# A change to a kernel

A Trainium2 kernel in Tile. Each change is traced through the code before it is run; then its result is given, and at the end why.

## The inputs

From the reference program:

~~~python
D_MODEL = 2048
BATCH = 1
SEQ = 256
DEPTH = 1
N_META = 16
BLOCK_Q = 128
ATT_HEAD_DIM = 64
ATT_V_DIM = 2 * ATT_HEAD_DIM
ATT_WIDTH = D_MODEL // 2
N_ATT_HEADS = ATT_WIDTH // ATT_V_DIM
CONV_WIDTH = D_MODEL // 2
CONV_K = 3
N_BRANCH = 2
QK_WIDTH = N_ATT_HEADS * 2 * ATT_HEAD_DIM
IN_WIDTH = 3 * QK_WIDTH + 3 * CONV_WIDTH
D_FF = ((8 * D_MODEL // 3 + 255) // 256) * 256
RMS_EPS = 1e-6
NEG_INF = -1e30
kernel_name = "hybrid_diffattn_shortconv_macaron"
_drawn_inputs = setup_inputs
def setup_inputs(seed: int = 0) -> dict:
    key = jax.random.key(seed)
    ks = jax.random.split(key, 24)
    D, F = D_MODEL, D_FF
    def nrm(k, shape, scale):
        return jax.random.normal(k, shape, jnp.float32) * scale
    def gain(k, shape):
        return 1.0 + 0.02 * jax.random.normal(k, shape, jnp.float32)
    return {
        "x": nrm(ks[0], (BATCH, SEQ, D), 1.0),
        "meta_tokens": nrm(ks[1], (N_META, D), 1.0),
        "norm_ffn1": gain(ks[2], (DEPTH, D)),
        "ffn1_w_gu": nrm(ks[3], (DEPTH, D, 2 * F), D ** -0.5),
        "ffn1_w_down": nrm(ks[4], (DEPTH, F, D), F ** -0.5),
        "norm_mix": gain(ks[5], (DEPTH, D)),
        "w_in": nrm(ks[6], (DEPTH, D, IN_WIDTH), D ** -0.5),
        "conv_w": nrm(ks[7], (DEPTH, CONV_K, CONV_WIDTH), CONV_K ** -0.5),
        "lambda_q1": nrm(ks[8], (DEPTH, ATT_HEAD_DIM), 0.1),
        "lambda_k1": nrm(ks[9], (DEPTH, ATT_HEAD_DIM), 0.1),
        "lambda_q2": nrm(ks[10], (DEPTH, ATT_HEAD_DIM), 0.1),
        "lambda_k2": nrm(ks[11], (DEPTH, ATT_HEAD_DIM), 0.1),
        "subln": gain(ks[12], (DEPTH, ATT_V_DIM)),
        "w_branch": nrm(ks[13], (DEPTH, N_BRANCH, ATT_WIDTH, D), ATT_WIDTH ** -0.5),
        "w_gate": nrm(ks[14], (DEPTH, D, N_BRANCH * D), D ** -0.5),
        "w_out": nrm(ks[15], (DEPTH, D, D), D ** -0.5),
        "norm_ffn2": gain(ks[16], (DEPTH, D)),
        "ffn2_w_gu": nrm(ks[17], (DEPTH, D, 2 * F), D ** -0.5),
        "ffn2_w_down": nrm(ks[18], (DEPTH, F, D), F ** -0.5),
        "norm_final": gain(ks[19], (D,)),
    }
def setup_inputs(seed=0):
    import zlib
    import numpy as np
    out = dict(_drawn_inputs(seed))
    spreads = {}
    factors = {'norm_ffn1': 5.104,
     'norm_mix': 2.727,
     'lambda_k1': 8.0,
     'lambda_q2': 8.0,
     'subln': 8.0,
     'norm_ffn2': 8.0,
     'norm_final': 2.911}
    for name, (base, spread) in spreads.items():
        noise = np.random.default_rng([zlib.crc32(name.encode()), seed]).standard_normal(out[name].shape)
        drawn = base * np.exp(spread * noise) if base else spread * noise
        out[name] = __import__('jax').numpy.asarray(drawn.astype(out[name].dtype))
    for name, factor in factors.items():
        out[name] = (out[name] * factor).astype(out[name].dtype)
    return out
~~~

## The kernel

This version passes the check below. Parts that the changes do not touch are left out, as marked.

~~~python
import math
from contextlib import ExitStack
import concourse.bass as bass
import concourse.tile as tile
from concourse import mybir
from concourse._compat import with_exitstack
from concourse.masks import make_identity
F32 = mybir.dt.float32
F32R = mybir.dt.float32r
AF = mybir.ActivationFunctionType
ALU = mybir.AluOpType
AX = mybir.AxisListType
P = 128
D = 2048
SEQ = 256
NMETA = 16
T = SEQ + NMETA
F = 5632
DC = D // P
GC = 4
GW = GC * P
W2 = D // 2
NH = 8
HD = 64
EPS = 1e-6
NEG = -1e30
LAM_INIT = 0.8 - 0.6 * math.exp(-0.3 * 0)
KB = 2
W_BUFS = 3
SCRATCH = 4096
N_EV = 8
ST_BUFS = 4
LB = 2
N_ACT = 26
EVICT_AT = 1
WARM = 6
HOLD = 3
LATER_AT = (4, 5)
MIXED = "DDDSDSDS"
SHORT = "DDDSDS"
@with_exitstack
def decoder_layer(ctx: ExitStack, tc: tile.TileContext, t, out):
    nc = tc.nc
    const = ctx.enter_context(tc.tile_pool(name="const", bufs=1))
    wpool = ctx.enter_context(tc.tile_pool(name="w", bufs=W_BUFS))
    apool = ctx.enter_context(tc.tile_pool(name="a", bufs=N_ACT))
    tmp = ctx.enter_context(tc.tile_pool(name="tmp", bufs=2))
    psum = ctx.enter_context(tc.tile_pool(name="ps", bufs=8, space=bass.MemoryType.PSUM))
    def bank(name):
        return psum.tile([P, 512], F32, tag="acc", name=name)
    def wide(shape, name):
        return tmp.tile(shape, F32, tag="wide", bufs=3, name=name)
    def ev(shape, name):
        return tmp.tile(shape, F32, tag="ev", bufs=N_EV, name=name)
    ident = const.tile([P, P], F32, name="ident")
    make_identity(nc, ident)
    warm = bank("warm")
    for _ in range(WARM):
        nc.tensor.matmul(warm[:, :P], ident, ident, start=True, stop=True)
    grow = const.tile([DC, P], F32, name="grow")
    nc.scalar.dma_start(out=grow, in_=t["norm_ffn1"][0].rearrange("(c p) -> c p", p=P))
    x = t["x"][0]
    xm = [apool.tile([NMETA, W2], F32, tag="act", name=f"xm{q}") for q in range(2)]
    xin = [[apool.tile([P, W2], F32, tag="act", name=f"xin{q}{i}") for i in range(2)] for q in range(2)]
    def load_x(k):
        q, cs = k // 2, slice(k % 2 * GW, (k % 2 + 1) * GW)
        for i in range(2):
            nc.sync.dma_start(out=xin[q][i][:, cs], in_=x[i * P : (i + 1) * P, k * GW : (k + 1) * GW])
    load_x(0)
    for q in range(2):
        nc.scalar.dma_start(out=xm[q], in_=t["meta_tokens"][:, q * W2 : (q + 1) * W2])
    NV = 2 * DC + 3 * NH + 1
    vrows = const.tile([NV, P], F32, name="vrows")
    G_MIX, G_FFN2, G_CONV, G_SUB = 0, DC, 2 * DC, NV - 1
    def load_gain(g0, src):
        nc.gpsimd.dma_start(out=vrows[g0 : g0 + DC, :], in_=src.rearrange("(c p) -> c p", p=P))
    load_gain(G_MIX, t["norm_mix"][0])
    load_gain(G_FFN2, t["norm_ffn2"][0])
# ... lines 79 to 82 left out
    lamv = const.tile([P, 4, HD], F32, name="lamv")
    for i, n in enumerate(("lambda_q1", "lambda_k1", "lambda_q2", "lambda_k2")):
        nc.gpsimd.dma_start(out=lamv[:, i, :], in_=t[n][0:1, :].to_broadcast([P, HD]))
    ones = const.tile([P, P], F32, name="ones")
    nc.vector.memset(ones, 1.0)
    mask = const.tile([P, T], F32, name="mask")
# ... lines 89 to 100 left out
    gain1 = const.tile([P, DC], F32, name="gain1")
    nc.vector.tensor_copy(gain1, gp[:, :DC])
    vec = const.tile([P, NV], F32, name="vec")
    def col(i):
        return vec[:, i : i + 1]
    lam = const.tile([P, 1], F32, name="lam")
    subg = const.tile([P, 1], F32, name="subg")
    def make_vec():
        vp = bank("vp")
        nc.tensor.transpose(vp[:, :NV], vrows, ident[:NV, :NV])
        nc.vector.tensor_copy(vec, vp[:, :NV])
    def make_lam():
        lprod = tmp.tile([P, 2, HD], F32, tag="lprod", bufs=1, name="lprod")
        nc.vector.tensor_mul(lprod, lamv[:, 0:4:2, :], lamv[:, 1:4:2, :])
        ldot = const.tile([P, 2], F32, name="ldot")
        nc.vector.tensor_reduce(out=ldot, in_=lprod, axis=AX.X, op=ALU.add)
        lexp = const.tile([P, 2], F32, name="lexp")
        nc.scalar.activation(lexp, ldot, AF.Exp)
        nc.vector.tensor_sub(lam, lexp[:, 0:1], lexp[:, 1:2])
        nc.vector.tensor_scalar_add(lam, lam, LAM_INIT)
        nc.vector.tensor_scalar_mul(subg, col(G_SUB), 1.0 - LAM_INIT)
    sF = [apool.tile([P, GC, T], F32, tag="act", name=f"s{g}") for g in range(DC // GC)]
    def s(c, t0, t1=T):
        return sF[c // GC][:, c % GC, t0:t1]
    class Act:
        def __init__(self, name, chunks, width):
            self.width = width
            self.tiles = [
                apool.tile([P, 2, 2, width], F32R, tag="act", name=f"{name}{g}") for g in range(chunks // 2)
            ]
        def both(self, c, t0, t1):
            return self.tiles[c // 2][:, c % 2, :, t0:t1]
        def part(self, c, lo, t0, t1):
            return self.tiles[c // 2][:, c % 2, lo, t0:t1]
    def split(act, g, src):
        for k in range(2):
            tl, f = act.tiles[2 * g + k], src[:, 2 * k : 2 * k + 2, :]
            nc.scalar.copy(out=tl[:, :, 0, :], in_=f)
            nc.vector.tensor_sub(tl[:, :, 1, :], f, tl[:, :, 0, :].bitcast(F32))
    def gain_split(h, c, gain):
        w = h.width
        hi, lo = h.part(c, 0, 0, w), h.part(c, 1, 0, w)
        a = nc.scalar.mul(hi, s(c, T - w), gain)
        b = nc.vector.scalar_tensor_tensor(
            out=lo, in0=s(c, T - w), scalar=gain, in1=hi.bitcast(F32), op0=ALU.mult, op1=ALU.subtract
        )
        return a.ins, b.ins
    class Norm:
        def __init__(self, n0, name):
            self.n0, self.name, self.ssq = n0, name, None
        def add(self, c):
            first = self.ssq is None
            if first:
                self.ssq = tmp.tile([P, T], F32, tag="ssq", name="ssq")
            sq = self.ssq if first else tmp.tile([P, T], F32, tag="sq", name="sq")
            nc.scalar.activation(sq[:, self.n0 :], s(c, self.n0), AF.Square)
            if not first:
                self.last = nc.vector.tensor_add(self.ssq[:, self.n0 :], self.ssq[:, self.n0 :], sq[:, self.n0 :])
        def end(self):
            n0 = self.n0
            ps = bank("ssq_ps")
            nc.tensor.matmul(ps[:, n0:T], ones, self.ssq[:, n0:], start=True, stop=True)
            ms = tmp.tile([P, T], F32, tag="ms", bufs=1, name="ms")
            nc.vector.tensor_scalar(ms[:, n0:], ps[:, n0:T], 1.0 / D, EPS, op0=ALU.mult, op1=ALU.add)
            self.rstd = tmp.tile([P, T], F32, tag="rstd", name="rstd")
            rsqrt(self.rstd[:, n0:], ms[:, n0:], [P, T - n0], self.name)
        def end_tok(self):
            ms = const.tile([P, 2], F32, name="tms" + self.name)
            for i in range(2):
                ps = bank("ssq_ps")
                nc.tensor.matmul(
                    ps[:, :1], self.ssq[:, NMETA + i * P : NMETA + (i + 1) * P], ones[:, 0:1], start=True, stop=True
                )
                nc.vector.tensor_scalar(ms[:, i : i + 1], ps[:, :1], 1.0 / D, EPS, op0=ALU.mult, op1=ALU.add)
            self.rtok = const.tile([P, 2], F32, name="rtok" + self.name)
            rsqrt(self.rtok, ms, [P, 2], "t" + self.name)
    def rsqrt(out_, ms, shape, name):
        a = tmp.tile([P, T], F32, tag="rsa", bufs=1, name="rsa" + name)[:, : shape[1]]
        nc.scalar.activation(a, ms, AF.Sqrt)
        nc.vector.reciprocal(out_, a)
        nc.vector.tensor_mul(a, out_, out_)
        nc.vector.tensor_mul(a, a, ms)
        nc.vector.tensor_scalar(a, a, -0.5, 1.5, op0=ALU.mult, op1=ALU.add)
        nc.vector.tensor_mul(out_, out_, a)
    pending = []
    side = []
    def linear(act, chunks, w, k0, c0, t0, t1, name, evict, before=None, side_at=(5, 9, 13)):
        n = t1 - t0
        kb = KB
        nl = kb if before is not None else LB * kb
        acc = [bank(f"{name}_{j}") for j in range(GC)]
        for b in range(0, len(chunks), kb):
            blk = chunks[b : b + kb]
            r0 = (k0 + blk[0]) * P
            wh = wpool.tile([P, kb, GW], F32R, tag="wh", name="wh")
            wl = wpool.tile([P, kb, GW], F32R, tag="wl", name="wl")
            m = len(blk)
            if b % nl == 0:
                st = wpool.tile([P, LB * kb, GW], F32, tag="st", bufs=ST_BUFS, name="st")
                ml = min(nl, len(chunks) - b)
                nc.sync.dma_start(
                    out=st[:, :ml, :],
                    in_=w[r0 : r0 + ml * P, c0 : c0 + GW].rearrange("(c p) f -> p c f", p=P),
                )
            sw = st[:, b % nl : b % nl + m, :]
            with ExitStack() as order:
                if before is not None:
                    for ins in before(blk):
                        order.enter_context(tc.issue_after(ins))
                nc.scalar.copy(out=wh[:, :m, :], in_=sw)
                nc.vector.tensor_sub(wl[:, :m, :], sw, wh[:, :m, :].bitcast(F32))
            for i, c in enumerate(blk):
                first, last = b + i == 0, b + i == len(chunks) - 1
                for j in range(GC):
                    a, f = acc[j][:, :n], slice(j * P, (j + 1) * P)
                    if 2 * n <= 512:
                        nc.tensor.matmul(acc[j][:, : 2 * n], wh[:, i, f], act.both(c, t0, t1), start=first, stop=False)
                    else:
                        nc.tensor.matmul(a, wh[:, i, f], act.part(c, 0, t0, t1), start=first, stop=False)
                        nc.tensor.matmul(a, wh[:, i, f], act.part(c, 1, t0, t1), start=False, stop=False)
                    nc.tensor.matmul(a, wl[:, i, f], act.part(c, 0, t0, t1), start=False, stop=last)
                if b + i == EVICT_AT:
                    flush()
                if b + i in side_at and side:
                    side.pop(0)()
        flush()
        pending.append(lambda: evict(acc))
    def total(ps, n):
        if 2 * n > 512:
            return ps[:, :n]
        b = ev([P, SEQ], "half")
        nc.scalar.copy(out=b[:, :n], in_=ps[:, n : 2 * n])
        nc.vector.tensor_add(b[:, :n], ps[:, :n], b[:, :n])
        return b[:, :n]
    def flush():
        while pending:
            pending.pop(0)()
    ng = F // GW
    halves = [list(range(0, (ng + 1) // 2)), list(range((ng + 1) // 2, ng))]
    def gate_up(h, half, w_gu, norm, n0, before=None):
        n = T - n0
        m = Act("m", len(half) * GC, n)
        for gi, g in enumerate(half):
            sg = wide([P, GC, T], "sg")
            def gate(pg, sg=sg):
                rstd = norm.rstd[:, n0:]
                for j in range(GC):
                    gs = ev([P, 2, T], "gs")
                    gt, sgm = gs[:, 0, :], gs[:, 1, :]
                    nc.vector.tensor_mul(gt[:, :n], total(pg[j], n), rstd)
                    nc.scalar.activation(sgm[:, :n], gt[:, :n], AF.Sigmoid)
                    nc.vector.tensor_mul(gt[:, :n], gt[:, :n], rstd)
                    nc.vector.tensor_mul(sg[:, j, :n], gt[:, :n], sgm[:, :n])
            def up(pu, sg=sg, gi=gi):
                for j in range(GC):
                    nc.vector.tensor_mul(sg[:, j, :n], total(pu[j], n), sg[:, j, :n])
                split(m, gi, sg[:, :, :n])
            linear(h, list(range(DC)), w_gu, 0, g * GW, 0, n, "pg", gate, before=before)
            before = None
            linear(h, list(range(DC)), w_gu, 0, F + g * GW, 0, n, "pu", up)
        return m
    class Chain:
        def __init__(self, engine):
            self.engine, self.last = engine, None
        def __getattr__(self, name):
            f = getattr(self.engine, name)
            def run(*a, **k):
                r = f(*a, **k)
                if self.last is not None:
                    tc.add_manual_dep(
                        r.ins,
                        self.last.name,
                        mybir.DependencyInfo(mybir.DependencyClass.NoSync, mybir.DependencyReason.DATA),
                        reason="chain",
                    )
                self.last = r.ins
                return r
            return run
    dve = Chain(nc.vector)
    todo = []
    class Pairs:
        def __init__(self, name, kinds):
            self.kinds, self.tiles, self.f = kinds, [], {}
            for g, kind in enumerate(kinds):
                if kind == "D":
                    self.tiles.append(apool.tile([P, 2, 2, SEQ], F32R, tag="act", name=f"{name}{g}"))
                else:
                    a = apool.tile([P, 2, 4, P], F32R, tag="act", name=f"{name}a{g}")
                    b = apool.tile([P, 2, 4, P], F32R, tag="act", name=f"{name}b{g}")
                    self.tiles.append((a, b))
        def part(self, c, lo, i):
            g, k = c // 2, c % 2
            if self.kinds[g] == "S":
                return self.block(g, (1, 0, 2, 3)[2 * k + i], lo)
            return self.tiles[g][:, k, lo, i * P : (i + 1) * P]
        def block(self, g, n, lo):
            a, b = self.tiles[g]
            return a[:, lo, n, :] if n < 4 else b[:, lo, n - 4, :]
        def combine(self, g, xf, v):
            a, b = self.tiles[g]
            def lo(tl, f):
                nc.scalar.copy(out=tl[:, 0], in_=f)
                v.tensor_sub(tl[:, 1], f, tl[:, 0].bitcast(F32))
            def first():
                v.tensor_sub(xf[:, 4:6, :], xf[:, 0:1, :].to_broadcast([P, 2, P]), xf[:, 1:4:2, :])
                v.tensor_sub(xf[:, 6, :], xf[:, 1, :], xf[:, 5, :])
                v.tensor_sub(xf[:, 7, :], xf[:, 2, :], xf[:, 6, :])
            return [lambda: lo(a, xf[:, 0:4, :]), first, lambda: lo(b, xf[:, 4:8, :])]
        def gained(self, c, gain):
# ... lines 310 to 322 left out
            if k:
                for step in self.combine(g, self.f.pop(g), nc.vector):
                    step()
        def turned(self, g, mt, k):
            pt = bank("mt_ps")
            mixed = self.kinds[g] == "S"
            for c in range(2):
                for i in range(2):
                    at = (1, 0, 2, 3)[2 * c + i] if mixed else 2 * c + i
                    nc.tensor.transpose(
                        pt[:, at * P : (at + 1) * P], mt[:, i, (2 * k + c) * P : (2 * k + c + 1) * P], ident
                    )
            if mixed:
                xf = wide([P, 8, P], "xf")
                nc.scalar.copy(out=xf[:, 0:4, :].rearrange("p a b -> p (a b)"), in_=pt)
                todo.extend(self.combine(g, xf, dve))
                return
            tl, f = self.tiles[g], pt.rearrange("p (c t) -> p c t", c=2)
            nc.scalar.copy(out=tl[:, :, 0, :], in_=f)
            todo.insert(0, lambda: dve.tensor_sub(tl[:, :, 1, :], f, tl[:, :, 0, :].bitcast(F32)))
    class Slot:
        def __init__(self, prep, products, room, after=()):
            self.prep, self.products, self.room, self.after = prep, products, room, list(after)
    def new_w():
        wh = wpool.tile([P, 2, GW], F32R, tag="wh", name="wh")
        wl = wpool.tile([P, 2, GW], F32R, tag="wl", name="wl")
        return wh, wl
    def cast(wt, sw):
        nc.scalar.copy(out=wt[0][:, : sw.shape[1], :], in_=sw)
    def rest(wt, sw):
        m = sw.shape[1]
        dve.tensor_sub(wt[1][:, :m, :], sw, wt[0][:, :m, :].bitcast(F32))
    class Mixed:
        def __init__(self, act, pairs, w, k0, c0, c1, name, evict, steps=(), hold=0):
            self.act, self.w, self.k0, self.c0, self.c1, self.name = act, w, k0, c0, c1, name
            self.kinds = ["D" if hold else act.kinds[g] for g in pairs]
            self.banks, self.count = {}, {}
            for kind in self.kinds:
                for n in ("C11", "C12", "C21") + (("D22",) if kind == "D" else ("P1", "P5", "P6", "P7")):
                    self.count[n] = self.count.get(n, 0) + (6 if kind == "D" else 3)
            self.whole = dict(self.count)
            self.slots = []
            for n, g in enumerate(pairs):
                if self.kinds[n] == "D":
                    self.direct(g, hold if n >= len(pairs) - (hold + 1) // 2 else 0, n == len(pairs) - 1)
                else:
                    self.mixed(g)
            for at, f in steps:
                self.slots[at].after.append(f)
            if hold:
                self.late(evict)
                return
            sl = self.slots
            sl[-3].after.append(lambda: evict.copies(self.banks))
            sl[-2].after.append(lambda: evict.soon(self.banks))
            sl[-1].after.append(lambda: evict.late(self.banks))
        def load(self, g):
            st = wpool.tile([P, 4, GW], F32, tag="st", bufs=ST_BUFS, name="st")
            st4 = st.rearrange("p (c q) f -> p c q f", c=2)
            r0 = (self.k0 + 2 * g) * P
            rows = self.w[r0 : r0 + 2 * P, :].rearrange("(c p) f -> p c f", p=P)
            c0, c1 = self.c0, self.c1
            if c1 == c0 + GW:
                nc.sync.dma_start(out=st4.rearrange("p c q f -> p c (q f)"), in_=rows[:, :, c0 : c0 + 2 * GW])
            else:
                for q, cq in enumerate((c0, c1)):
                    nc.sync.dma_start(out=st4[:, :, q, :], in_=rows[:, :, cq : cq + GW])
            return st
        def product(self, n, lhs, wh, wl):
            if n not in self.banks:
                self.banks[n] = bank(self.name + n)
            ps, count = self.banks[n], self.count
            for x, wt in ((lhs(0), wh), (lhs(1), wh), (lhs(0), wl)):
                nc.tensor.matmul(ps, x, wt, start=count[n] == self.whole[n], stop=count[n] == 1)
                count[n] -= 1
        def direct(self, g, hold, last):
            v = {}
            self.held = getattr(self, "held", [])
            def prep(k):
                if k == 0:
                    v["st"] = self.load(g)
                sw = v["st"][:, 2 * k : 2 * k + 2, :]
                v[k] = new_w()
                cast(v[k], sw)
                rest(v[k], sw)
            def half(k, i, q):
                wh, wl = v[k]
                self.product(
                    ("C11", "C12", "C21", "D22")[2 * i + q],
                    lambda lo: self.act.part(2 * g + k, lo, i),
                    wh[:, q, :], wl[:, q, :],
                )
            def products(k):
                kept = hold and (2 if last else hold - 2) >= 2 - k
                for i in range(2):
                    if i and kept:
                        self.held.append(lambda q: half(k, 1, q))
                        continue
                    for q in range(2):
                        half(k, i, q)
            for k in range(2):
                self.slots.append(Slot(lambda k=k: prep(k), lambda k=k: products(k), 2))
        def mixed(self, g):
            v = {}
            def part(x, n, wt, q):
                self.product(n, lambda lo: self.act.block(g, x, lo), wt[0][:, q, :], wt[1][:, q, :])
            def raw():
                st = v["st"] = self.load(g)
                v["r"], v["a"] = new_w(), new_w()
                ta = v["ta"] = wpool.tile([P, 2, GW], F32, tag="sum", bufs=2, name="ta")
                cast(v["r"], st[:, 0:4:2, :])
                dve.tensor_add(ta, st[:, 0:4:3, :], st[:, 1:2, :].to_broadcast([P, 2, GW]))
                cast(v["a"], ta)
                rest(v["r"], st[:, 0:4:2, :])
            def sums():
                st, ta = v["st"], v["ta"]
                v["b"] = new_w()
                tb = v["tb"] = wpool.tile([P, 2, GW], F32, tag="sum", bufs=2, name="tb")
                dve.tensor_add(tb[:, 0, :], ta[:, 0, :], st[:, 3, :])
                dve.tensor_add(tb[:, 1, :], tb[:, 0, :], st[:, 2, :])
                cast(v["b"], tb)
                rest(v["a"], ta)
            def sums2():
                rest(v["b"], v["tb"])
            def single():
                v["s"] = new_w()
                sw = v["st"][:, 3:4, :]
                cast(v["s"], sw)
                rest(v["s"], sw)
            def p(*xs):
                for x, n, key, q in xs:
                    part(x, n, v[key], q)
# ... lines 455 to 459 left out
            ]
        def late(self, evict):
            def first():
                for q in range(2):
                    evict(0, q, self.banks["C11" if q == 0 else "C12"])
            def second(q):
                for f in self.held:
                    f(q)
                evict(1, q, self.banks["C21" if q == 0 else "D22"])
            self.slots[-1].after += [first, lambda: second(0), lambda: second(1)]
    def stream(linears, ahead=2):
        slots = [x for l in linears for x in l.slots]
        for n in range(ahead):
            slots[n].prep()
        for n, slot in enumerate(slots):
            if n + ahead < len(slots):
                slots[n + ahead].prep()
            slot.products()
            if n == EVICT_AT:
                flush()
            for f in slot.after:
# ... lines 481 to 487 left out
        def copies(self, B):
            self.q1, self.q5 = ev([P, GW], "q1"), ev([P, GW], "q5")
            nc.scalar.copy(out=self.q1, in_=B["P1"])
            nc.scalar.copy(out=self.q5, in_=B["P5"])
    class Gated(Evict):
        def __init__(self, gi, norm, mt):
            self.gi, self.norm, self.mt = gi, norm, mt
        def soon(self, B):
            self.q5d, self.w = ev([P, GW], "q5d"), ev([P, GW], "w")
            dve.tensor_add(self.q5d, B["D22"], self.q5)
            dve.tensor_sub(self.w, B["P6"], self.q1)
        def late(self, B):
            q1, q5, q5d, w = self.q1, self.q5, self.q5d, self.w
            r = [self.norm.rtok[:, i : i + 1] for i in range(2)]
            mt = self.mt["mt"] = wide([P, 2, GW], "mt")
            w2, g0, g1, u0 = [ev([P, GW], n) for n in ("w2", "g0", "g1", "u0")]
            dve.tensor_add(w2, B["P7"], w)
            def gate(g, op, c, x, r):
                op(g, B[c], x)
                nc.scalar.activation(g, g, AF.Silu, scale=r)
            def out_(i, u, g):
                dve.scalar_tensor_tensor(out=mt[:, i, :], in0=u, scalar=r[i], in1=g, op0=ALU.mult, op1=ALU.mult)
            todo.extend([
                lambda: gate(g0, dve.tensor_add, "C11", q1, r[0]),
                lambda: gate(g1, dve.tensor_sub, "C21", w2, r[1]),
                lambda: dve.tensor_add(w, w, q5),
                lambda: dve.tensor_add(u0, B["C12"], w),
                lambda: out_(0, u0, g0),
                lambda: dve.tensor_add(q5d, w2, q5d),
                lambda: out_(1, q5d, g1),
            ])
    class Added(Evict):
        def __init__(self, v, after):
            self.v, self.after = v, after
        def plus(self, i, q, x, f=0.5):
            v = self.v[i][q]
            dve.scalar_tensor_tensor(out=v, in0=x, scalar=f, in1=v, op0=ALU.mult, op1=ALU.add)
        def soon(self, B):
            self.w = ev([P, GW], "w")
            self.plus(1, 1, B["D22"])
            dve.tensor_sub(self.w, B["P6"], self.q1)
        def late(self, B):
            q1, q5, w = self.q1, self.q5, self.w
            w2 = ev([P, GW], "w2")
            dve.tensor_add(w2, B["P7"], w)
            todo.extend([
                lambda: self.plus(0, 0, B["C11"]),
                lambda: self.plus(1, 0, B["C21"]),
                lambda: self.plus(0, 1, B["C12"]),
                lambda: dve.tensor_add(w, w, q5),
                lambda: self.plus(1, 0, w2, -0.5),
                lambda: self.plus(0, 1, w),
                lambda: dve.tensor_add(w2, w2, q5),
                lambda: self.plus(1, 1, w2),
                lambda: self.plus(0, 0, q1),
            ])
            for i in range(2):
                for q in range(2):
                    todo.append(lambda i=i, q=q: self.after(i, q))
    h1 = Act("h1", DC, T)
    norm1 = Norm(0, "1")
    def prep(c):
        pt = bank("pt")
        q, cs = c // NH, slice(c % NH * P, (c % NH + 1) * P)
        nc.tensor.transpose(pt[:, :NMETA], xm[q][:, cs], ident[:NMETA, :NMETA])
        for i in range(2):
            nc.tensor.transpose(pt[:, NMETA + i * P : NMETA + (i + 1) * P], xin[q][i][:, cs], ident)
        v = nc.vector.tensor_copy(s(c, 0), pt[:, :T])
        a, b = gain_split(h1, c, gain1[:, c : c + 1])
        return a, v.ins
    def before1(blk):
        c = blk[0]
        if c // 2 + 1 < 4:
            load_x(c // 2 + 1)
        r = []
        for k in blk:
            a, v = prep(k)
            r = [a, v]
        if c:
            for k in blk:
                norm1.add(k - 2)
        if c == DC - 2:
            for k in blk:
                norm1.add(k)
            pending.append(norm1.end)
            side.append(make_vec)
            def lam_step():
                with tc.issue_after(norm1.last.ins):
                    make_lam()
            side.append(lam_step)
        return r
    h2 = Act("h2", DC, T)
    norm2 = Norm(0, "2")
    def after1(c):
        gain_split(h2, c, col(G_MIX + c))
        norm2.add(c)
        if c == DC - 1:
            side.append(norm2.end)
    for half in halves:
        m = gate_up(h1, half, t["ffn1_w_gu"][0], norm1, 0, before1 if half is halves[0] else None)
        for c in range(0, DC, GC):
            def down(pd, c=c, final=half is halves[-1]):
                for j in range(GC):
                    nc.vector.scalar_tensor_tensor(
                        out=s(c + j, 0), in0=pd[j][:, :T], scalar=0.5, in1=s(c + j, 0), op0=ALU.mult, op1=ALU.add
                    )
                    if final:
                        after1(c + j)
            linear(m, list(range(len(half) * GC)), t["ffn1_w_down"][0], half[0] * GC, c * P, 0, T, "pd", down)
    w_in, w_gate, w_out = t["w_in"][0], t["w_gate"][0], t["w_out"][0]
    w_br = t["w_branch"][0]
    allk = list(range(DC))
    qT, kT = [None, None], [None, None]
    vA = apool.tile([NMETA, NH, P], F32, tag="act", name="vA")
    vN = [apool.tile([P, 2, GC, P], F32, tag="act", name=f"vN{g}") for g in range(2)]
    oN = [apool.tile([P, 2, GC, P], F32, tag="act", name=f"oN{g}") for g in range(2)]
    osq = const.tile([P, 2, NH], F32, name="osq")
    def qk_evict(dst, g, n0, nm):
        def f(ps):
            tl = apool.tile([P, GC, T - n0], F32, tag="act", name=f"{nm}T{g}")
            for j in range(GC):
                nc.vector.tensor_mul(tl[:, j, :], total(ps[j], T - n0), norm2.rstd[:, n0:])
            dst[g] = tl
        return f
    def v_evict(g):
        def f(ps):
# ... lines 614 to 617 left out
            def meta():
                pa = bank("pa")
                for j in range(GC):
                    nc.tensor.transpose(pa[:NMETA, j * P : (j + 1) * P], vt[:, j, :NMETA], ident)
                nc.vector.tensor_copy(vA[:, g * GC : (g + 1) * GC, :].rearrange("p c v -> p (c v)"), pa[:NMETA, :])
            def real(i):
                pv = bank("pv")
                for j in range(GC):
                    nc.tensor.transpose(pv[:, j * P : (j + 1) * P], vt[:, j, NMETA + i * P : NMETA + (i + 1) * P], ident)
                nc.scalar.copy(out=vN[g][:, i, :, :].rearrange("p c v -> p (c v)"), in_=pv)
            def all_():
                meta()
                real(0)
                real(1)
            side.insert(0, all_)
        return f
    class Unit:
        def __init__(self, h, qt):
            self.h, self.qt, self.g, self.j = h, qt, h // GC, h % GC
        def scores(self):
# ... lines 638 to 649 left out
            mx = tmp.tile([P, 2], F32, tag="mx", name="mx")
            nc.vector.tensor_reduce(out=mx, in_=sc[:, :, :nk], axis=AX.X, op=ALU.max, negate=True)
            sm = tmp.tile([P, 2], F32, tag="sm", name="sm")
# ... lines 653 to 656 left out
            rs = tmp.tile([P, 2], F32, tag="rs", name="rs")
# ... lines 658 to 664 left out
        def turn(self):
            qt, sc = self.qt, self.sc
            pa = bank("aT")
            nc.tensor.transpose(pa[:NMETA, 2 * P : 3 * P], sc[:, 0, :NMETA], ident)
            for i in range(qt + 1):
                nc.tensor.transpose(pa[:, i * P : (i + 1) * P], sc[:, 0, NMETA + i * P : NMETA + (i + 1) * P], ident)
            ab = ev([P, 3, P], "ab")
            self.aA, self.aB = ab[:NMETA, 2, :], ab[:, :2, :]
            nc.scalar.copy(out=self.aA, in_=pa[:NMETA, 2 * P : 3 * P])
            nc.scalar.copy(
                out=self.aB[:, : qt + 1, :].rearrange("p i k -> p (i k)"), in_=pa[:, : (qt + 1) * P]
            )
        def values(self):
            h, qt, g, j = self.h, self.qt, self.g, self.j
            po = bank("po")
            nc.tensor.matmul(po[:, :P], self.aA, vA[:, h, :], start=True, stop=False)
            for i in range(qt + 1):
                nc.tensor.matmul(po[:, :P], self.aB[:, i, :], vN[g][:, i, j, :], start=False, stop=i == qt)
            nc.vector.tensor_copy(oN[g][:, qt, j, :], po[:, :P])
            junk = tmp.tile([P, P], F32, tag="junk", bufs=1, name="junk")
            nc.scalar.activation(junk, oN[g][:, qt, j, :], AF.Square, accum_out=osq[:, qt, h : h + 1])
    ya = Act("ya", NH, SEQ)
    ors = const.tile([P, 2 * NH], F32, name="ors")
    def att_norm():
        oms = const.tile([P, 2 * NH], F32, name="oms")
        nc.vector.tensor_scalar(
            oms, osq.rearrange("p a b -> p (a b)"), 1.0 / P, EPS, op0=ALU.mult, op1=ALU.add
        )
        rsqrt(ors, oms, [P, 2 * NH], "o")
    yf = [None, None]
    def att_out(h):
        def f():
            g, j = h // GC, h % GC
            if j == 0:
                yf[g] = wide([P, GC, SEQ], "yf")
            pt = bank("yt")
            for qt in range(2):
                o = oN[g][:, qt, j, :]
                nc.vector.tensor_scalar_mul(o, o, ors[:, qt * NH + h : qt * NH + h + 1])
                nc.tensor.transpose(pt[:, qt * P : (qt + 1) * P], o, ident)
            nc.vector.tensor_scalar_mul(yf[g][:, j, :], pt[:, :SEQ], subg)
            if j == GC - 1:
                split(ya, g, yf[g])
# ... lines 708 to 714 left out
            def att_step(i):
                def f():
                    if 0 <= i - 2 < len(units):
                        units[i - 2].values()
                    if 0 <= i - 1 < len(units):
                        units[i - 1].turn()
                    if i < len(units):
                        units[i].scores()
                return f
# ... lines 724 to 729 left out
    for g in range(2):
        cg = wide([P, GC, T], "cg")
        yv = apool.tile([P, GC, SEQ], F32, tag="act", name=f"yv{g}")
        def c_evict(ps, cg=cg):
            for j in range(GC):
                nc.vector.tensor_mul(cg[:, j, :nu], ps[j][:, :nu], norm2.rstd[:, n0:])
                nc.vector.tensor_mul(cg[:, j, :nu], cg[:, j, :nu], norm2.rstd[:, n0:])
        def u_evict(ps, cg=cg, yv=yv, g=g):
            for j in range(GC):
                nc.vector.tensor_mul(cg[:, j, :nu], ps[j][:, :nu], cg[:, j, :nu])
                taps = [col(G_CONV + k * NH + g * GC + j) for k in range(3)]
                nc.vector.tensor_scalar_mul(yv[:, j, :], cg[:, j, 0:SEQ], taps[0])
                for k in (1, 2):
                    nc.vector.scalar_tensor_tensor(
                        out=yv[:, j, :], in0=cg[:, j, k : k + SEQ], scalar=taps[k], in1=yv[:, j, :],
                        op0=ALU.mult, op1=ALU.add,
                    )
        def b_evict(ps, yv=yv, g=g):
            for j in range(GC):
                nc.vector.tensor_mul(yv[:, j, :], yv[:, j, :], norm2.rstd[:, NMETA:])
                nc.vector.tensor_mul(yv[:, j, :], total(ps[j], SEQ), yv[:, j, :])
            split(yc, g, yv)
        linear(h2, allk, w_in, 0, 4 * W2 + g * GW, n0, T, "c", c_evict)
        linear(h2, allk, w_in, 0, 5 * W2 + g * GW, n0, T, "u", u_evict)
        linear(h2, allk, w_in, 0, 3 * W2 + g * GW, NMETA, T, "b", b_evict)
    mg = Act("mg", DC, SEQ)
    for d in range(D // GW):
        mf = wide([P, GC, T], "mf")
        for br, y in ((1, yc), (0, ya)):
            gt = wide([P, GC, SEQ], "gate")
            def g_evict(ps, gt=gt):
                for j in range(GC):
                    nc.vector.tensor_mul(gt[:, j, :], total(ps[j], SEQ), norm2.rstd[:, NMETA:])
                nc.scalar.activation(gt, gt, AF.Sigmoid)
            def z_evict(ps, br=br, gt=gt, mf=mf, d=d):
                for j in range(GC):
                    if br == 1:
                        nc.vector.tensor_mul(mf[:, j, :SEQ], total(ps[j], SEQ), gt[:, j, :])
                    else:
                        nc.vector.tensor_mul(gt[:, j, :], total(ps[j], SEQ), gt[:, j, :])
                        nc.vector.tensor_add(mf[:, j, :SEQ], mf[:, j, :SEQ], gt[:, j, :])
                if br == 0:
                    split(mg, d, mf[:, :, :SEQ])
            linear(h2, allk, w_gate, 0, br * D + d * GW, NMETA, T, "g", g_evict)
            while side and br == 0 and d == 0:
                side.pop(0)()
            linear(y, list(range(NH)), w_br[br], 0, d * GW, 0, SEQ, "z", z_evict)
    h3 = Pairs("h3", MIXED)
    norm3 = Norm(NMETA, "3")
    sT = [[apool.tile([P, W2], F32, tag="act", name=f"sT{i}{q}") for q in range(2)] for i in range(2)]
    def turn(d, i):
        pt = bank("st_ps")
        for j in range(GC):
            nc.tensor.transpose(pt[:, j * P : (j + 1) * P], s(d * GC + j, NMETA + i * P, NMETA + (i + 1) * P), ident)
        nc.scalar.copy(out=sT[i][d // 2][:, d % 2 * GW : (d % 2 + 1) * GW], in_=pt)
    for d in range(D // GW):
        def o_evict(ps, d=d):
            for j in range(GC):
                c = d * GC + j
                for k in range(2):
                    nc.vector.tensor_add(s(c, NMETA), ps[j][:, k * SEQ : (k + 1) * SEQ], s(c, NMETA))
                h3.gained(c, col(G_FFN2 + c))
                norm3.add(c)
            if d == D // GW - 1:
                side.insert(0, norm3.end_tok)
            side.extend(lambda d=d, i=i: turn(d, i) for i in range(2))
        linear(mg, allk, w_out, 0, d * GW, 0, SEQ, "o", o_evict)
    gfin = [apool.tile([P, W2], F32, tag="act", name=f"gfin{q}") for q in range(2)]
    fss = const.tile([P, 2, 2 * 2], F32, name="fss")
    def finish(i):
        ssq = const.tile([P, 1], F32, name=f"fssq{i}")
        nc.vector.tensor_reduce(out=ssq, in_=fss[:, i, :], axis=AX.X, op=ALU.add)
        fms = const.tile([P, 1], F32, name=f"fms{i}")
        nc.vector.tensor_scalar(fms, ssq, 1.0 / D, EPS, op0=ALU.mult, op1=ALU.add)
        fr = const.tile([P, 1], F32, name=f"fr{i}")
        rsqrt(fr, fms, [P, 1], f"f{i}")
        for q in range(2):
            y = sT[i][q]
            if q:
                nc.scalar.mul(y, y, fr)
            else:
                nc.vector.tensor_scalar_mul(y, y, fr)
            nc.sync.dma_start(out=out[i * P : (i + 1) * P, q * W2 : (q + 1) * W2], in_=y)
    w_gu, w_down = t["ffn2_w_gu"][0], t["ffn2_w_down"][0]
    thirds = [list(range(0, 4)), list(range(4, 8)), list(range(8, ng))]
    linears, turns = [], []
    def side_step():
        if side:
            side.pop(0)()
    def load_gfin():
        for q in range(2):
            nc.gpsimd.dma_start(
                out=gfin[q],
                in_=t["norm_final"][q * W2 : (q + 1) * W2].rearrange("(o d) -> o d", o=1).to_broadcast([P, W2]),
            )
    for third in thirds:
        kinds = MIXED if len(third) == GC else SHORT
        m = Pairs("m", kinds)
        for gi, g in enumerate(third):
            mt = {}
            steps = list(zip(LATER_AT, turns))
            if not linears:
                steps += [(at, side_step) for at in range(2, 14)]
            linears.append(
                Mixed(h3, range(DC // 2), w_gu, 0, g * GW, F + g * GW, "pg", Gated(gi, norm3, mt), steps)
            )
            turns = [lambda m=m, gi=gi, mt=mt, k=k: m.turned(2 * gi + k, mt["mt"], k) for k in range(2)]
        final = third is thirds[-1]
        for u in range(2):
            def after(i, q, u=u, final=final):
                if not final:
                    return
                v = sT[i][u][:, q * GW : (q + 1) * GW]
                k = u * 2 + q
                sq = wide([P, GW], "fsq")
                nc.scalar.activation(sq, v, AF.Square, accum_out=fss[:, i, k : k + 1])
                dve.tensor_mul(v, v, gfin[u][:, q * GW : (q + 1) * GW])
                if k == 3:
                    finish(i)
            def down(i, q, ps, u=u, after=after):
                v = sT[i][u][:, q * GW : (q + 1) * GW]
                dve.scalar_tensor_tensor(out=v, in0=ps, scalar=0.5, in1=v, op0=ALU.mult, op1=ALU.add)
                after(i, q)
            last = final and u == 1
            v = [[sT[i][u][:, q * GW : (q + 1) * GW] for q in range(2)] for i in range(2)]
            steps = list(zip(LATER_AT, turns))
            if final and u == 0:
                steps.append((0, load_gfin))
            linears.append(
                Mixed(
                    m, range(len(kinds)), w_down, third[0] * GC, u * W2, u * W2 + GW, "pd",
                    down if last else Added(v, after), steps, HOLD if last else 0,
                )
            )
            turns = []
    stream(linears)
_INS = [
# ... lines 867 to 870 left out
def kernel(**inputs):
    import numpy as _np
    import concourse.bacc as _bacc
    from concourse.bass_utils import run_bass_kernel_spmd as _run
    nc = _bacc.Bacc("TRN2", target_bir_lowering=False, num_devices=1, dynamic_dma_scratch_size=SCRATCH)
    arrays, args = {}, {}
    for name in _INS:
        a = _np.ascontiguousarray(inputs[name])
        arrays[f"in_{name}_dram"] = a
        args[name] = nc.dram_tensor(f"in_{name}_dram", a.shape, mybir.dt.from_np(a.dtype), kind="ExternalInput").ap()
    out = nc.dram_tensor("out_dram", (1, SEQ, D), F32, kind="ExternalOutput").ap()
    with tile.TileContext(nc) as tc:
        decoder_layer(tc, args, out[0])
    r = _run(nc, [arrays], core_ids=[0])
    return r.results[0]["out_dram"]
~~~

## The check

Each version is built for the chip and then run in the instruction-level simulator with its race detector on. The run must end, and the outputs must be finite and agree with the reference within bounds. A version can fail by a data race, a semaphore race, a deadlock, NaN or inf, wrong values, a read of memory that it has not written, or a refusal by the build. The simulator fills memory that was never written with NaN and refuses most reads of bytes that still belong to an earlier tile. Tile gives a tile its slot at its first write; tiles of one tag take their slots in the order in which the code first writes them, while other ready work may be reordered; a deadlock over slots is found when the kernel is built. The race detector takes semaphore waits and drains, with what follows from them, as order. Queue order serves between TensorE's matmuls and transposes, except in the row-tile case below; on another engine it does not order a compute instruction's write after an earlier compute instruction's read, whatever the distance. It also counts as data races, when nothing orders them, two engines on one PSUM bank and 32-partition quadrant, reads included; two matmuls from different row tiles of one tiling mode into one bank and quadrant; and two Pool instructions in which different Q7 cores both read or both write the same 16 partitions, the cores being counted from each operand's start partition. A wait on an engine's compute instruction covers its earlier compute instructions. Most reads of SBUF or PSUM bytes last written under another tensor's name are refused, padding included.

## Change 1, to the kernel above

~~~diff
--- before.py
+++ after.py
@@ -34,6 +34,7 @@
 N_ACT = 26
 EVICT_AT = 1
 WARM = 6
+SPARE = 3
 HOLD = 3
 LATER_AT = (4, 5)
 MIXED = "DDDSDSDS"
@@ -184,7 +185,7 @@
         nc.vector.tensor_mul(out_, out_, a)
     pending = []
     side = []
-    def linear(act, chunks, w, k0, c0, t0, t1, name, evict, before=None, side_at=(5, 9, 13)):
+    def linear(act, chunks, w, k0, c0, t0, t1, name, evict, before=None, side_at=(5, 9, 13), evict_at=EVICT_AT):
         n = t1 - t0
         kb = KB
         nl = kb if before is not None else LB * kb
@@ -203,12 +204,12 @@
                     in_=w[r0 : r0 + ml * P, c0 : c0 + GW].rearrange("(c p) f -> p c f", p=P),
                 )
             sw = st[:, b % nl : b % nl + m, :]
-            with ExitStack() as order:
-                if before is not None:
-                    for ins in before(blk):
-                        order.enter_context(tc.issue_after(ins))
-                nc.scalar.copy(out=wh[:, :m, :], in_=sw)
-                nc.vector.tensor_sub(wl[:, :m, :], sw, wh[:, :m, :].bitcast(F32))
+            if before is not None:
+                before.first(blk)
+            a = nc.scalar.copy(out=wh[:, :m, :], in_=sw)
+            v = nc.vector.tensor_sub(wl[:, :m, :], sw, wh[:, :m, :].bitcast(F32))
+            if before is not None:
+                before.ahead(blk, a.ins, v.ins)
             for i, c in enumerate(blk):
                 first, last = b + i == 0, b + i == len(chunks) - 1
                 for j in range(GC):
@@ -219,7 +220,7 @@
                         nc.tensor.matmul(a, wh[:, i, f], act.part(c, 0, t0, t1), start=first, stop=False)
                         nc.tensor.matmul(a, wh[:, i, f], act.part(c, 1, t0, t1), start=False, stop=False)
                     nc.tensor.matmul(a, wl[:, i, f], act.part(c, 0, t0, t1), start=False, stop=last)
-                if b + i == EVICT_AT:
+                if b + i == evict_at:
                     flush()
                 if b + i in side_at and side:
                     side.pop(0)()
@@ -256,8 +257,11 @@
                     nc.vector.tensor_mul(sg[:, j, :n], total(pu[j], n), sg[:, j, :n])
                 split(m, gi, sg[:, :, :n])
             linear(h, list(range(DC)), w_gu, 0, g * GW, 0, n, "pg", gate, before=before)
+            more = {}
+            if before is not None:
+                more = dict(side_at=(1, 3, 5, 7, 11, 13), evict_at=9)
             before = None
-            linear(h, list(range(DC)), w_gu, 0, F + g * GW, 0, n, "pu", up)
+            linear(h, list(range(DC)), w_gu, 0, F + g * GW, 0, n, "pu", up, **more)
         return m
     class Chain:
         def __init__(self, engine):
@@ -431,9 +435,9 @@
                 v["r"], v["a"] = new_w(), new_w()
                 ta = v["ta"] = wpool.tile([P, 2, GW], F32, tag="sum", bufs=2, name="ta")
                 cast(v["r"], st[:, 0:4:2, :])
+                rest(v["r"], st[:, 0:4:2, :])
                 dve.tensor_add(ta, st[:, 0:4:3, :], st[:, 1:2, :].to_broadcast([P, 2, GW]))
                 cast(v["a"], ta)
-                rest(v["r"], st[:, 0:4:2, :])
             def sums():
                 st, ta = v["st"], v["ta"]
                 v["b"] = new_w()
@@ -546,36 +550,54 @@
                     todo.append(lambda i=i, q=q: self.after(i, q))
     h1 = Act("h1", DC, T)
     norm1 = Norm(0, "1")
-    def prep(c):
-        pt = bank("pt")
-        q, cs = c // NH, slice(c % NH * P, (c % NH + 1) * P)
-        nc.tensor.transpose(pt[:, :NMETA], xm[q][:, cs], ident[:NMETA, :NMETA])
-        for i in range(2):
-            nc.tensor.transpose(pt[:, NMETA + i * P : NMETA + (i + 1) * P], xin[q][i][:, cs], ident)
-        v = nc.vector.tensor_copy(s(c, 0), pt[:, :T])
-        a, b = gain_split(h1, c, gain1[:, c : c + 1])
-        return a, v.ins
-    def before1(blk):
-        c = blk[0]
-        if c // 2 + 1 < 4:
-            load_x(c // 2 + 1)
-        r = []
-        for k in blk:
-            a, v = prep(k)
-            r = [a, v]
-        if c:
-            for k in blk:
-                norm1.add(k - 2)
-        if c == DC - 2:
-            for k in blk:
-                norm1.add(k)
-            pending.append(norm1.end)
+    class First:
+        def __init__(self):
+            self.v = {}
+        def turned(self, c):
+            pt = bank("pt")
+            q, cs = c // NH, slice(c % NH * P, (c % NH + 1) * P)
+            nc.tensor.transpose(pt[:, :NMETA], xm[q][:, cs], ident[:NMETA, :NMETA])
+            for i in range(2):
+                nc.tensor.transpose(pt[:, NMETA + i * P : NMETA + (i + 1) * P], xin[q][i][:, cs], ident)
+            nc.vector.tensor_copy(s(c, 0), pt[:, :T])
+        def first(self, blk):
+            c = blk[0]
+            if c // 2 + 1 < 4:
+                load_x(c // 2 + 1)
+            if c:
+                return
+            self.turned(0)
+            gain_split(h1, 0, gain1[:, 0:1])
+            self.turned(1)
+            spare = bank("spare")
+            for _ in range(SPARE):
+                nc.tensor.matmul(spare[:, :P], ident, ident, start=True, stop=True)
+        def ahead(self, blk, a, v):
+            c = blk[0]
+            with tc.issue_after(a), tc.issue_after(v):
+                if c == 0:
+                    gain_split(h1, 1, gain1[:, 1:2])
+                for k in (c + 2, c + 3):
+                    if k < DC:
+                        self.turned(k)
+                        gain_split(h1, k, gain1[:, k : k + 1])
+                if c >= DC // 2:
+                    for k in blk:
+                        norm1.add(k - DC // 2)
+            if c < DC - 2:
+                return
+            def add(c):
+                for k in range(c, c + 2):
+                    norm1.add(k)
+                if c == DC - 2:
+                    norm1.end()
+            side.extend(lambda c=c: add(c) for c in range(DC // 2, DC, 2))
             side.append(make_vec)
             def lam_step():
                 with tc.issue_after(norm1.last.ins):
                     make_lam()
             side.append(lam_step)
-        return r
+    before1 = First()
     h2 = Act("h2", DC, T)
     norm2 = Norm(0, "2")
     def after1(c):
@@ -796,23 +818,33 @@
         linear(mg, allk, w_out, 0, d * GW, 0, SEQ, "o", o_evict)
     gfin = [apool.tile([P, W2], F32, tag="act", name=f"gfin{q}") for q in range(2)]
     fss = const.tile([P, 2, 2 * 2], F32, name="fss")
-    def finish(i):
+    pre = const.tile([P, 2], F32, name="pre")
+    froot = const.tile([P, 1], F32, name="froot")
+    def begin(i):
         ssq = const.tile([P, 1], F32, name=f"fssq{i}")
-        nc.vector.tensor_reduce(out=ssq, in_=fss[:, i, :], axis=AX.X, op=ALU.add)
-        fms = const.tile([P, 1], F32, name=f"fms{i}")
-        nc.vector.tensor_scalar(fms, ssq, 1.0 / D, EPS, op0=ALU.mult, op1=ALU.add)
-        fr = const.tile([P, 1], F32, name=f"fr{i}")
-        rsqrt(fr, fms, [P, 1], f"f{i}")
-        for q in range(2):
-            y = sT[i][q]
-            if q:
+        dve.tensor_reduce(out=ssq, in_=fss[:, i, :3], axis=AX.X, op=ALU.add)
+        dve.tensor_scalar(pre[:, i : i + 1], ssq, 1.0 / D, EPS, op0=ALU.mult, op1=ALU.add)
+    def finish(i, parts):
+        fms, fr, a = [const.tile([P, 1], F32, name=f"{n}{i}") for n in ("fms", "fr", "fa")]
+        dve.tensor_scalar(fms, fss[:, i, 3:4], 1.0 / D, pre[:, i : i + 1], op0=ALU.mult, op1=ALU.add)
+        nc.scalar.activation(a, fms, AF.Sqrt)
+        dve.reciprocal(fr, a)
+        dve.scalar_tensor_tensor(out=a, in0=fr, scalar=fr, in1=fms, op0=ALU.mult, op1=ALU.mult)
+        dve.tensor_scalar(a, a, -0.5, 1.5, op0=ALU.mult, op1=ALU.add)
+        dve.tensor_mul(fr, fr, a)
+        for k in (3, 0, 2, 1):
+            y = parts[k]
+            if k == 3:
                 nc.scalar.mul(y, y, fr)
             else:
-                nc.vector.tensor_scalar_mul(y, y, fr)
-            nc.sync.dma_start(out=out[i * P : (i + 1) * P, q * W2 : (q + 1) * W2], in_=y)
+                dve.tensor_scalar_mul(y, y, fr)
+            (nc.scalar if k == 3 else nc.sync).dma_start(
+                out=out[i * P : (i + 1) * P, k * GW : (k + 1) * GW], in_=y
+            )
     w_gu, w_down = t["ffn2_w_gu"][0], t["ffn2_w_down"][0]
     thirds = [list(range(0, 4)), list(range(4, 8)), list(range(8, ng))]
     linears, turns = [], []
+    parts = [{}, {}]
     def side_step():
         if side:
             side.pop(0)()
@@ -843,9 +875,19 @@
                 k = u * 2 + q
                 sq = wide([P, GW], "fsq")
                 nc.scalar.activation(sq, v, AF.Square, accum_out=fss[:, i, k : k + 1])
-                dve.tensor_mul(v, v, gfin[u][:, q * GW : (q + 1) * GW])
-                if k == 3:
-                    finish(i)
+                if (i, k) == (1, 1):
+                    nc.scalar.activation(froot, fss[:, 1, 1:2], AF.Sqrt)
+                y = ev([P, GW], "y") if u else v
+                step = lambda: dve.tensor_mul(y, v, gfin[u][:, q * GW : (q + 1) * GW])
+                parts[i][k] = y
+                if not u:
+                    todo.append(step)
+                    return
+                step()
+                if k == 2:
+                    begin(i)
+                else:
+                    finish(i, parts[i])
             def down(i, q, ps, u=u, after=after):
                 v = sT[i][u][:, q * GW : (q + 1) * GW]
                 dve.scalar_tensor_tensor(out=v, in0=ps, scalar=0.5, in1=v, op0=ALU.mult, op1=ALU.add)
~~~

### Trace

1. The hunks, in order.
 - `SPARE = 3`: a constant.
 - `linear` gains `evict_at=EVICT_AT`.
 - In `linear`, `before.first(blk)` runs ahead of the cast pair (`wh`, `wl`) and `before.ahead(blk, a.ins, v.ins)` after it. The `issue_after` edges now run from the casts to the preparation.
 - `flush()` fires at `b + i == evict_at`.
 - `gate_up`: the first "pu" linear gets `side_at=(1, 3, 5, 7, 11, 13), evict_at=9`. This touches PSUM tag "acc", `pending` and `side`.
 - `raw`: `rest(v["r"], ...)` moves ahead of the `ta` add.
 - Class `First`: transposes run one block ahead, bank "spare" is new, and norm1 adds lag by 8 chunks. The last four add pairs, and `norm1.end`, move into `side`.
 - `begin`/`finish`: new const tiles `pre`, `froot`, `fms`, `fr`, `fa`; stores become [P, 512] pieces.
 - `after`: `y` comes from tag "ev" for u = 1, the u = 0 gain multiply goes to `todo`, and a Sqrt into `froot` is added.

2. Are the names in `linear` sound? `a` and `v` are taken as instruction results and `.ins` is read at once. `a` is rebound in the `j` loop to a PSUM slice only after `before.ahead`. The next block rebinds it from `nc.scalar.copy`. This closes.

3. Is every x column loaded before its transpose?
 - `load_x(0)` covers chunks 0-3 and precedes all of it.
 - Block 0: `first` issues `load_x(1)` (chunks 4-7), then turns 0 and 1; `ahead` turns 2 and 3.
 - Block 2: `load_x(2)` (8-11); `ahead` turns 4 and 5.
 - Block 4: `load_x(3)` (12-15), turning 6 and 7. Block 6 turns 8 and 9.
 - Block 12 turns 14 and 15. Block 14 has k = 16, 17 and `if k < DC` stops it.
 Every DMA write is traced before its read, so the dependency exists.

4. Is h1 ready for each matmul? Chunk 0 is split in `first`. Chunk 1 is split in `ahead` at c == 0, before the `for i, c in enumerate(blk)` loop. Chunk k ≥ 2 is split one block early. All 16 are written once.

5. Are the norm1 sums complete? At c = 8, 10, 12, 14 the line `norm1.add(k - DC // 2)` adds chunks 0-7. The `side` lambdas add 8-15 through `c=c`. The last one, with c == 14, calls `norm1.end()`. Each chunk is added exactly once. `norm1.last` is set before `lam_step` runs.

6. When does each side step run? In the first "pg" linear, `side_at` is (5, 9, 13). `side` is filled only at block 14 (`if c < DC - 2: return`), so nothing pops there, since 14 and 15 are not listed. At its end `side` is [add 8, add 10, add 12, add 14 + end, make_vec, lam_step]. The closing `flush()` has nothing from norm1 to run, and then `pending` receives `gate`. In the first "pu" linear:
 - index 1: add 8, 9
 - index 3: add 10, 11
 - index 5: add 12, 13
 - index 7: add 14, 15 and `norm1.end()`
 - index 9: `flush()` runs `gate`
 - index 11: `make_vec`
 - index 13: `lam_step`
 In trace order `self.rstd` is set at 7, before `gate` reads `norm.rstd` at 9, so there is no missing attribute.

7. Are there PSUM slots for that order? The pool is `bufs=8`, and every `bank` is [P, 512] F32 = 2 KiB, one bank under tag "acc"; the Trainium skill's PSUM page gives 8 such banks per partition. Live tiles when index 7 of "pu" is reached:
 - `pg_0`..`pg_3`: written through the "pg" linear. Their only readers are in `gate`: `nc.vector.tensor_mul(gt[:, :n], total(pg[j], n), rstd)`.
 - `pu_0`..`pu_3`: first written at index 0, still accumulating (`stop=last` only at 15). Their readers are in `up`, later still.
 That is 4 + 4 = 8. The "pt", "spare", "gp" and "warm" banks were all first written earlier and can be released.

8. `norm1.end()` then takes `ps = bank("ssq_ps")` and writes it with `nc.tensor.matmul(ps[:, n0:T], ones, ...)`. This is the ninth live tile. Can any of the eight be freed first? With n = 272, 2n = 544 > 512, so `total` returns `ps[:, :n]` with no earlier copy out. Each read of `pg_j` is therefore the multiply that takes `rstd` as its second operand. `rstd` is written by `rsqrt` from `ms`, which reads `ssq_ps`. So `ssq_ps` needs a slot from pg, the pg release needs `gate`, `gate` needs `rstd`, and `rstd` needs `ssq_ps`. The pu release needs `up`, which multiplies by `sg` written by `gate`, so it joins the same cycle.

9. Could reordering save it? Tiles of one tag are first written in code order, so `ssq_ps` cannot take a slot ahead of `pu_0`..`pu_3`, which are written at index 0. The old code placed `norm1.end` in `pending` during block 14 of "pg", and the final `flush()` of "pg" ran it before any pu bank was written: 4 live pg banks plus one. That placement is gone. The cycle holds on every schedule.

10. Do `make_vec` and `lam_step` add to it? `make_vec` at 11 takes "vp" after `gate` at 9, when the pg banks could be released. That one would be fine.

11. `spare`: three matmuls, no reader, each `start=True`, operands `ident`. It is written between pt1 and pt2, at which time acc banks are not yet written. It closes.

12. `raw`: `rest(v["r"], ...)` reads `wt[0]` cast one line before, and `ta` is still written before `cast(v["a"], ta)`. Values are unchanged.

13. The final norm. The last `Mixed` takes the `late` path: i = 0 gives k = 2, then k = 3; then i = 1 the same. `begin(i)` sums `fss[:, i, :3]`, whose columns 0, 1 come from u = 0 and 2 from just before. `finish` adds column 3 as `fss/D + pre`, and `pre` already holds EPS. The chain is fr·(1.5 − 0.5·fr²·fms), the same Newton step. `parts[i]` has keys 0-3 by then. `froot` reads `fss[:, 1, 1:2]`, written on the line above. The deferred u = 0 `step` captures per-call `y` and `v`; the draining of `todo` is in the left-out part of `stream`, so that order is not decided here.

14. Operands: [P, 1] scalars are in SBUF F32, `ev` for `y` is [P, 512] = 2 KiB under a tag whose largest tile is [P, 2, T] = 2176 B, so no growth there. Const growth is tens of bytes. No refusal is seen.

15. Weighing. The certain fault is step 8: at index 7 of the first "pu" linear the ninth "acc" tile waits for a slot that only its own result can free. It is met while slots are allocated at build time, before any simulation, so it precedes any possible tail ordering trouble. The forecast is a deadlock over PSUM slots found by the build.

Verdict before the run: it deadlocks (chance of passing: 3 in 100).

### Result

The version deadlocked.

~~~text
DeadlockException: Deadlock detected!
Tile ssq_ps_684 (needed by I-685, InstMatmult from kernel.py::163) is waiting for a slot of tag 'acc' of pool 'ps' (bufs=8); all of that tag's slots are held by pg_0_151, pg_1_152, pg_2_153, pg_3_154, pu_0_540, pu_1_541, pu_2_542, pu_3_543.
Tile wh_945 (needed by I-947, InstTensorCopy from kernel.py::209) is waiting for a slot of tag 'wh' (without tag= or offset=, a tile's tag is its name) of pool 'w' (bufs=3); all of that tag's slots are held by wh_849, wh_887, wh_915.
Tile st_1173 (needed by I-1174, InstDMACopy from kernel.py::202) is waiting for a slot of tag 'st' (without tag= or offset=, a tile's tag is its name) of pool 'w' (bufs=4); all of that tag's slots are held by st_1033, st_1095, st_917, st_975.
If the tiles on a line above must be live at the same time, raise bufs= for their tag or give some of them another tag.
  line 924, in kernel: with tile.TileContext(nc) as tc:
~~~

## Trying a fix

Step 8 found this: ssq_ps_684 is its ninth "acc" tile, pg_0_151 to pg_3_154 and pu_0_540 to pu_3_541's siblings through pu_3_543 its eight. norm1.end must be traced before "pu" writes; then make_vec must stay behind gate.

~~~diff
--- before.py
+++ after.py
@@ -260,5 +260,5 @@
             more = {}
             if before is not None:
-                more = dict(side_at=(1, 3, 5, 7, 11, 13), evict_at=9)
+                more = dict(side_at=(11, 13), evict_at=9)
             before = None
             linear(h, list(range(DC)), w_gu, 0, F + g * GW, 0, n, "pu", up, **more)
@@ -592,5 +592,5 @@
                 if c == DC - 2:
                     norm1.end()
-            side.extend(lambda c=c: add(c) for c in range(DC // 2, DC, 2))
+            pending.extend(lambda c=c: add(c) for c in range(DC // 2, DC, 2))
             side.append(make_vec)
             def lam_step():
~~~

The closing flush of the first "pg" linear now runs the four add pairs and norm1.end, with four pg banks and one ssq_ps live. In "pu", gate is traced at 9, then make_vec at 11 and lam_step at 13, so vp can take a released bank. All sums stay complete. The remaining risk is the rewritten final norm and the left-out draining of todo, which the build failure hid; both look sound as printed. Chance of passing: 87 in 100.

The patched version passed the check.

The run confirms that the patched version builds and passes the check, though it was not run on a chip. The patch cures the fault. It gives up the spreading of the last four add pairs over the first `"pu"` linear, and keeps the late `gate`. "pu_3_541's siblings" is false: the message has `pu_1_541` and `pu_3_543`. "make_vec must stay behind gate" is unproven: `gate` needs nothing of `make_vec`. "both look sound as printed" does not hold for the draining of `todo`: its lines in `stream` are left out, so only the passing run speaks for it.

## Why change 1 failed

The rules of the check decide the case: a tile takes its slot at its first write, and tiles of one tag are first written in code order. A bank first written after the pu banks therefore cannot go ahead of them. Before the change, `pending.append(norm1.end)` protected these lines, because the closing `flush()` of the first `"pg"` linear ran it while only the four pg accumulators were held.

On a chip. The build stops while the instructions are being ordered, so no program exists and nothing reaches a chip.

The trace in hindsight. The forecast before the run was right. Step 8 decided it, and step 9 closed the reordering escape and named the old placement that had prevented the cycle.

Step 14 is false in "Const growth is tens of bytes": four tiles are new (`pre`, `froot` and two `fa`), 20 bytes of data but 128 bytes per partition once each is padded to 32. Its finding, no refusal for space, stands. Step 1 is false where it lists `fms` and `fr` among the new const tiles: the old `finish` already made `fms{i}` and `fr{i}` in `const`. Nothing in the verdict rests on it.

Step 13 left the drain of `todo` open because those lines of `stream` are left out. The patched version keeps that tail, so the simulator and its race detector accept it. The trace named no second fault, and the run showed none.

To carry over. When a reduction's end is moved later among PSUM accumulations, count the live banks of the tag at its new place, and check whether the bank it asks for feeds the very evictions that would free one.
